# A change to a kernel

A Trainium2 kernel in raw Bass. Each change is traced through the code before it is run; then its result is given, and at the end why.

## The inputs

From the reference program:

~~~python
D_MODEL = 1024
BATCH = 1
SEQ = 1024
DEPTH = 1
MEM_LEN = 256
BRANCH_WIDTH = 512
N_BRANCHES = 5
GDN_HEADS = 4
GDN_HEAD_DIM = 128
GDN_CONV = 4
GDN_CHUNK = 64
CONF_WIDTH = 31
SWA_Q_HEADS = 8
SWA_KV_HEADS = 2
SWA_HEAD_DIM = 64
WINDOW = 128
REL_BUCKETS = 32
REL_MAX_DIST = 128
LRU_BLOCKS = 8
LRU_BLOCK_W = BRANCH_WIDTH // LRU_BLOCKS
LRU_CONV = 4
LRU_C = 8.0
XATTN_HEADS = 4
XATTN_HEAD_DIM = BRANCH_WIDTH // XATTN_HEADS
NORM_EPS = 1e-6
SPLIT_SIZES = (3 * BRANCH_WIDTH, BRANCH_WIDTH, GDN_HEADS, GDN_HEADS,
               2 * BRANCH_WIDTH, BRANCH_WIDTH,
               SWA_Q_HEADS * SWA_HEAD_DIM, 2 * SWA_KV_HEADS * SWA_HEAD_DIM, BRANCH_WIDTH,
               BRANCH_WIDTH, BRANCH_WIDTH,
               XATTN_HEADS * XATTN_HEAD_DIM, BRANCH_WIDTH,
               N_BRANCHES * D_MODEL)
IN_COLS = sum(SPLIT_SIZES)
_first_inputs = first_inputs
DEPTH_2 = 2
HEAD_DIM = 128
EPS = 1e-6
ROPE_THETA = 500000.0
ROT_DIM = HEAD_DIM // 4
N_MEM = 256
def setup_inputs(seed=0):
    out = dict(first_inputs(seed))
    for name, value in second_inputs(seed + 1).items():
        if name != "x":
            out[name + "_2"] = value
    return out
def setup_inputs(seed=0):
    import zlib
    import numpy as np
    out = dict(_drawn_inputs(seed))
    spreads = {}
    factors = {}
    for name, (base, spread) in spreads.items():
        noise = np.random.default_rng([zlib.crc32(name.encode()), seed]).standard_normal(out[name].shape)
        drawn = base * np.exp(spread * noise) if base else spread * noise
        out[name] = __import__('jax').numpy.asarray(drawn.astype(out[name].dtype))
    for name, factor in factors.items():
        out[name] = (out[name] * factor).astype(out[name].dtype)
    return out
~~~

## The kernel

This version passes the check below. Parts that the changes do not touch are left out, as marked.

~~~python
from contextlib import ExitStack
import numpy as np
import concourse.bass as bass
from concourse import mybir
F32 = mybir.dt.float32
F32R = mybir.dt.float32r
I32 = mybir.dt.int32
ACT = mybir.ActivationFunctionType
ALU = mybir.AluOpType
AX = mybir.AxisListType.X
P = 128
T = 1024
D = 1024
KD = D // P
HALF = 512
W = 512
MEM = 256
NEG = -1.0e30
EPS = 1e-6
C_AQKV, C_AZ, C_BA = 0, 1536, 2048
C_GLU, C_BZ = 2056, 3080
C_CQ, C_CKV, C_CZ = 3592, 4104, 4360
C_DX, C_DZ, C_EQ, C_EZ, C_GATE = 4872, 5384, 5896, 6408, 6920
C2_V, C2_X, C2_Q, C2_Z = 3072, 3584, 4096, 4608
# ... lines 25 to 31 stand in the diff
C_PACE = 1.3
D_PACE = 0.8
HEAD_PACE = 1.3
E_ATT_TIME = 90.0
AHEAD_PACE = 2.0
MEMORY_TILE = 3.3
def bucket_of(dist):
    n = np.maximum(dist, 0)
    exact = REL_BUCKETS // 2
    large = exact + (np.log(np.maximum(n, 1) / exact) / np.log(REL_MAX_DIST / exact)
                     * (REL_BUCKETS - exact)).astype(np.int32)
    return np.where(n < exact, n, np.minimum(large, REL_BUCKETS - 1))
def constant_parts():
    i = np.arange(P)[:, None]
    j = np.arange(P)[None, :]
    c = {}
    c["ident"] = (i == j)
# ... lines 49 to 51 left out
    for lv in range(NLEVEL):
        s = 1 << lv
        c[f"lev{lv}"] = ((i // (2 * s)) == (j // (2 * s))) & ((i // s) % 2 == 0) & ((j // s) % 2 == 1)
# ... lines 55 to 66 left out
def bias_parts():
# ... lines 68 to 72 left out
    mask = np.zeros((P, 384), np.float32)
    mask[:8] = np.where(ok, 0.0, NEG)
    flip = np.eye(P, dtype=np.float32)[::-1]
    return np.ascontiguousarray(np.concatenate([hot, mask, flip], axis=1))
# ... lines 77 to 85 left out
        self.sem, self.base = sem, base
    def nth(self, i):
        return self.base + i + 1
# ... lines 89 to 96 left out
    def take(self, name, n):
        sem = self.sem(name)
        base = self.next[name]
        self.next[name] = base + n
        return Event(sem, base)
class Run:
    def __init__(self, t0, n, src, nk):
        self.t0, self.n, self.src, self.nk = t0, n, src, nk
        self.pairs = n // 2
# ... lines 106 to 113 left out
def _hybrid(nc, ctx, A, out):
    def sb(name, shape, dt=F32):
        return ctx.enter_context(nc.sbuf_tensor(name, shape, dt))
    sig = Signals(nc, ctx)
    _, CAT, NCONST = constants()
# ... lines 119 to 126 left out
    acc = sb("acc", [P, KD, T])
# ... lines 128 to 135 left out
    ps = ctx.enter_context(nc.psum_tensor("ps", [P, 8, HALF], F32))
# ... lines 137 to 141 left out
    ident, ones = C("ident"), C("ones")
    def wt(j, half=None):
        return wrk[:, j, :] if half is None else wrk[:, j, half * HALF:(half + 1) * HALF]
    b_in = A["b_in"][0]
    segs = []
    def seg(name, ap):
        segs.append((name, ap))
# ... lines 149 to 171 left out
    for name, ap in segs:
        COL[name] = nrows
        n, done = ap.shape[0], 0
        while done < n:
            k = min(n - done, P - nrows % P)
            row_loads.append((nrows // P, nrows % P, k, ap[done:done + k]))
# ... lines 178 to 189 left out
    def run(pairs, src0, src1, nk0=KD, nk1=KD):
        nonlocal ntiles
        r = Run(ntiles, 2 * pairs, (src0, src1), (nk0, nk1))
        runs.append(r)
        ntiles += 2 * pairs
        return r
    def run_one(src):
        nonlocal ntiles
        r = Run(ntiles, 1, (src, None), (KD, KD))
        runs.append(r)
# ... lines 200 to 205 left out
    def tiles_of(w, first, step=P):
# ... lines 207 to 220 left out
    def section():
        sections.append({"dense": [], "aux": [], "side": []})
# ... lines 223 to 225 left out
    def stage(name, us=5.0, ahead=(), **fns):
        sections[-1][thread_now[0]].append((name, us, fns, ahead))
# ... lines 228 to 230 left out
        def link(self, ins):
            self.eng.wait_ge(self.sem, self.mark(ins))
# ... lines 233 to 280 left out
    def project(name, r, dst, bias=None, rhs=None, n=HALF, before=None, ready=None, pace=1.0):
        def f_pe(pe):
            return dense_run(pe, r, rhs or rhs_h, rhs or rhs_h, n, ready)
        def f_act(act):
            for j in range(r.n):
                for b in range(2):
# ... lines 287 to 290 left out
                    if bias is None:
                        nc.scalar.activation(dst(j, b), ps[:, b, 0:n], ACT.Copy).then_inc(dense_free[b], 1)
                    else:
                        nc.scalar.activation(dst(j, b), ps[:, b, 0:n], ACT.Identity,
# ... lines 295 to 300 left out
    def gate_z(name, r, o, bias, sz, yfirst=0, o_ready=None):
# ... lines 302 to 313 left out
        def f_dve(dve):
            ch = chains["dve"]
            for j in range(r.n):
                for b in range(2):
# ... lines 318 to 325 left out
                    nc.vector.tensor_tensor(lo, o(j, b), hi.bitcast(F32), ALU.subtract).then_inc(done.sem, 1)
        stage(name, dense_us(r), ("pe",), pe=f_pe, act=f_act, dve=f_dve)
        return done
    def merge(name, r, gate_bias, first, gt, y_ready, pace=1.0):
        done = sig.take("merged", 2 * r.pairs)
        def f_pe(pe):
            return dense_run(pe, r, rhs_h, rhs_y, ready=y_ready, ready_at=1)
        def f_act(act):
            for i in range(r.pairs):
# ... lines 335 to 341 left out
        def f_dve(dve):
            ch = chains["dve"]
            for i in range(r.pairs):
                for b in range(2):
# ... lines 346 to 348 left out
                    a = acc[:, i, b * HALF:(b + 1) * HALF]
# ... lines 350 to 415 left out
        stage(name, us, pe=f_pe, act=f_act_all, dve=f_dve)
    def split_emit(src, g, hi, lo, n, tmp=3, first=0):
        def emit(ch, k, b, root):
# ... lines 419 to 421 left out
            ch.link(nc.vector.tensor_tensor(lo(k, b), t, hi(k, b).bitcast(F32), ALU.subtract))
        return emit
    def acc_at(k, b):
        return acc[:, k, b * HALF:(b + 1) * HALF]
    SQ = 8
    class Roots:
        def __init__(self, name, bank, first, row):
# ... lines 429 to 434 left out
            self.spread = sig.take(name + "_spread", 2)
# ... lines 436 to 457 left out
        def to_columns(self, pe, b):
            pe.wait_ge(self.inverted.sem, self.inverted.nth(b))
            for c in range(4):
                mm = nc.tensor.matmul(ps[:, self.bank + b, c * P:(c + 1) * P],
                                      self.inverse[:, 4 * b + c:4 * b + c + 1].to_broadcast([P, P]), ident,
                                      start=True, stop=True)
            mm.then_inc(self.spread.sem, 1)
        def there(self, dve, b):
            dve.wait_ge(self.spread.sem, self.spread.nth(b))
# ... lines 467 to 507 left out
    class Parts:
        def __init__(self, g):
            self.g = g
            self.scaled = sig.take("h_scaled", 2 * KD)
# ... lines 512 to 517 left out
        def scale(self, dve, i, root):
            if i >= 8:
                dve.wait_ge(self.parted.sem, self.parted.nth(i - 8))
            nc.vector.scalar_tensor_tensor(self.kept(i), acc_at(i % KD, i // KD), col(self.g, i % KD), root, ALU.mult,
                                           ALU.mult).then_inc(self.scaled.sem, 1)
            if i >= 2:
                self.second(dve, i - 2)
        def round(self, act, i):
            act.wait_ge(self.scaled.sem, self.scaled.nth(i))
            nc.scalar.activation(self.of(h_hi, i), self.kept(i), ACT.Copy).then_inc(self.rounded.sem, 1)
        def second(self, dve, i):
            dve.wait_ge(self.rounded.sem, self.rounded.nth(i))
            nc.vector.tensor_tensor(self.of(h_lo, i), self.kept(i), self.of(h_hi, i).bitcast(F32),
                                    ALU.subtract).then_inc(self.parted.sem, 1)
    def part_ready(parted):
        return lambda pe, k, b: pe.wait_ge(parted.sem, parted.nth(b * KD + k))
    def head_norm(name, tile, n, scale, factor, sq=4, rs=6, us=80.0, ready=None):
# ... lines 535 to 538 left out
        N = 2 * n + 2
# ... lines 540 to 572 left out
        stage(name, us, pe=f_pe, act=f_act, dve=f_dve)
        return normed
    def conv(ch, tiles, dsts, taps, wcol, bcol=None):
# ... lines 576 to 592 left out
    def layer_norm(name, tile, nk, width, g, tmp, finish=None, us=50.0, ready=None, rooted=None):
# ... lines 594 to 599 left out
        scaled = sig.take("ln_scaled", 2 * nk)
# ... lines 601 to 617 left out
        def f_act(act):
# ... lines 619 to 632 left out
            if finish:
                for b in range(2):
                    for k in range(nk):
                        yield at(0.7, 0.3, b, k + 1)
                        act.wait_ge(scaled.sem, scaled.nth(b * nk + k))
                        finish(k, b).then_inc(finished.sem, 1)
        def f_dve(dve):
# ... lines 640 to 646 left out
            for b in range(2):
# ... lines 648 to 650 left out
                for k in range(nk):
                    yield at(0.7, 0.29, b, k)
                    nc.vector.scalar_tensor_tensor(tile(k, b), tile(k, b), g(k), wt(rs, b), ALU.mult,
                                                   ALU.mult).then_inc(scaled.sem, 1)
        stage(name, us, pe=f_pe, act=f_act, dve=f_dve)
        return finished
    def softplus(name, a, e, z, z2, q):
        s_e = sig.take("softplus_exp", 1)
        def f_act(act):
            ch = chains["act"]
            ch.link(nc.scalar.activation(e, a, ACT.Abs))
            nc.scalar.activation(e, e, ACT.Exp, scale=-1.0).then_inc(s_e.sem, 1)
# ... lines 663 to 675 left out
        stage(name, 6.0, act=f_act, dve=f_dve)
# ... lines 677 to 679 left out
    def attention(name, steps, width, scale, has_bias, normalize, spt, ptt, pv, take, sinks=None, stats=None, us=0):
        N = len(steps)
# ... lines 682 to 687 left out
        turned = sig.take("probs_turned", N)
# ... lines 689 to 691 left out
        S = ps[:, 2:4, :].rearrange("p a (u w) -> p (a u) w", w=256)
# ... lines 693 to 697 left out
        def f_pe(pe):
# ... lines 699 to 706 left out
            for n in range(N):
# ... lines 708 to 714 left out
                for u in range(4):
                    for kb in range(nkb):
                        mm = nc.tensor.transpose(PT[:, kb, u, :], SB[:, u, lo + kb * P:lo + (kb + 1) * P], ident)
                mm.then_inc(turned.sem, 1)
# ... lines 719 to 724 left out
        def f_act(act):
            for n in range(N):
                yield (n + 0.3) * per
                act.wait_ge(maxed.sem, maxed.nth(n))
                for u in range(4):
                    src = SB[:, u, lo:256] if has_bias else S[:, u, lo:256]
                    ins = nc.scalar.activation(SB[:, u, lo:256], src, ACT.Exp, bias=nmx[:, u:u + 1],
                                               scale=1.0 if has_bias else scale, accum_out=den[:, u:u + 1])
                if sinks is not None:
                    nc.scalar.activation(esk, esk, ACT.Exp).then_inc(expd.sem, 1)
# ... lines 735 to 737 left out
                act.wait_ge(turned.sem, turned.nth(n))
                if n >= 1:
                    act.wait_ge(mixed.sem, mixed.nth(n - 1))
                nc.scalar.activation(PB[:, 0:nkb], PT[:, 0:nkb], ACT.Copy).then_inc(pt_ready.sem, 1)
        def f_dve(dve):
# ... lines 743 to 746 left out
            for n in range(N):
                yield (n + 0.05) * per
                dve.wait_ge(scored.sem, scored.nth(n))
                if n >= 1:
                    dve.wait_ge(turned.sem, turned.nth(n - 1))
# ... lines 752 to 759 left out
                if sinks is not None:
                    ch.link(nc.vector.tensor_tensor(mx, mx, sinks(n), ALU.max))
                    ch.link(nc.vector.tensor_tensor(esk, sinks(n), mx, ALU.subtract))
# ... lines 763 to 786 left out
    def load(act, dst, src):
        nloads[0] += 1
        act.dma_start(dst, src).then_inc(loaded, 16)
# ... lines 790 to 809 left out
    gains = acc[:, 7, :]
# ... lines 811 to 813 left out
    def inputs_act(act):
        ch = chains["act"]
        def squares(n):
            act.wait_ge(x_loaded[n], 16)
            return nc.scalar.activation(acc[:, n % 4, :], wt(1 + n), ACT.Square, accum_out=x_squares[:, n:n + 1])
# ... lines 819 to 823 left out
        def rounded(n):
            act.wait_ge(x_turned.sem, x_turned.nth(n))
            nc.scalar.activation(h_hi[:, :, n * P:(n + 1) * P], x_in_turn(n), ACT.Copy).then_inc(x_rounded.sem, 1)
# ... lines 827 to 848 left out
    for table, row, k, ap in row_loads:
        dst = wt(0)[row:row + k, table * P:(table + 1) * P]
        small_loads.append((dst.rearrange("p (u j) -> p u j", u=2) if len(ap.shape) == 3 else dst, ap))
    small_loads.append((a_small, A["a_log"][0].partition_broadcast(P)))
    small_loads.append((dt_small, A["a_dt_bias"][0].partition_broadcast(P)))
    warm = small[:, 343:344]
    def inputs_pe(pe):
        pe.wait_ge(ident_loaded, 16)
        for n in range(NX):
            yield (0.2, 0.25, 0.3, 0.35, 0.5, 0.56, 0.62, 0.68)[n]
            if n == 4:
                pe.wait_ge(rows_in, 16 * len(small_loads))
                pe.wait_ge(x_parted.sem, x_parted.nth(1))
                for j, rows in enumerate(TABLE_ROWS):
                    mm = nc.tensor.transpose(ps[:, 4, j * P:j * P + rows], wt(0)[0:rows, j * P:(j + 1) * P],
                                             ident[0:rows, 0:rows])
# ... lines 865 to 869 left out
            for d in range(KD):
                mm = nc.tensor.transpose(x_in_turn(n)[:, d, :], wt(1 + n)[:, d * P:(d + 1) * P], ident)
            mm.then_inc(x_turned.sem, 1)
    def inputs_dve(dve):
        ch = chains["dve"]
        nc.vector.memset(warm, 1.0).then_inc(table_ready.sem, 1)
        dve.wait_ge(gain_loaded, 16)
        def second_part(n):
            dve.wait_ge(x_rounded.sem, x_rounded.nth(n))
            at = slice(n * P, (n + 1) * P)
            nc.vector.tensor_tensor(h_lo[:, :, at], x_in_turn(n), h_hi[:, :, at].bitcast(F32),
                                    ALU.subtract).then_inc(x_parted.sem, 1)
# ... lines 882 to 897 left out
    stage("inputs turned and normed", 40.0, pe=inputs_pe, act=inputs_act, dve=inputs_dve)
# ... lines 899 to 907 left out
    def send(act, dst, src, b):
        act.dma_start(dst, src).then_inc(away_done[b], 16)
# ... lines 910 to 913 left out
    def project_away(name, r, bias, func=None, pace=AHEAD_PACE):
# ... lines 915 to 918 left out
        def f_act(act):
            for j in range(r.n):
                for b in range(2):
# ... lines 922 to 925 left out
                    ins = nc.scalar.activation(wt(10, b), ps[:, b, :], f if bias or f != ACT.Identity else ACT.Copy,
# ... lines 927 to 932 left out
    def fetch(name, pairs, us=10.0, before=None):
        def f_act(act):
# ... lines 935 to 938 left out
            for tile, place in pairs:
# ... lines 940 to 942 left out
        stage(name, us, act=f_act)
# ... lines 944 to 953 left out
    def gate_stored(name, o, z_first, us=16.0):
        done = sig.take("y_done", 8)
        def f_dve(dve):
            ch = chains["dve"]
            for b in range(2):
                ngates[b] += 1
                for j in range(4):
# ... lines 961 to 966 left out
                    nc.vector.tensor_tensor(y_lo[:, j, b * HALF:(b + 1) * HALF], o(j, b), hi.bitcast(F32),
                                            ALU.subtract).then_inc(done.sem, 1)
        stage(name, us, dve=f_dve)
# ... lines 970 to 975 left out
    def a_tile(j, b=None):
        if j < 8:
            return acc[:, j, :] if b is None else acc_at(j, b)
# ... lines 979 to 992 left out
    def memory_kv(name, w_kv, which, first):
# ... lines 994 to 996 left out
        for kind in range(2):
# ... lines 998 to 1005 left out
            def f_act(act, r=r, kind=kind):
                for b in range(2):
                    room(act, b)
                for j in range(r.n):
                    yield (j + 1) / r.n
                    out_ready(act, r.t0 + j, 1)
                    for b in range(2):
                        nc.scalar.activation(wt(10)[:, j * MEM + b * P:j * MEM + (b + 1) * P],
                                             ps[:, j % 2, b * P:(b + 1) * P], ACT.Copy).then_inc(dense_free[b], 1)
# ... lines 1015 to 1029 left out
    for i in range(2):
        project_away("C q", run(1, lambda _, i=i: cq(i, 0), lambda _, i=i: cq(i, 1)),
# ... lines 1032 to 1040 left out
    beta_t = small[:, 0:64].rearrange("p (n h) -> p n h", h=8)
    g_t = small[:, 64:128].rearrange("p (n h) -> p n h", h=8)
    gc_t = small[:, 128:192].rearrange("p (n h) -> p n h", h=8)
    def ba_turn(pe):
# ... lines 1045 to 1047 left out
        for n in range(8):
            mm = nc.tensor.transpose(ps[:, 2, n * 8:n * 8 + 8], wt(10)[0:8, n * P:(n + 1) * P], ident[0:8, 0:8])
        mm.then_inc(logits_turned.sem, 1)
    stage("A turn", 10.0, pe=ba_turn)
    def ba_copy(dve):
        ch = chains["dve"]
        ch.link(nc.vector.tensor_copy(small[:, 0:64], ps[:, 2, 0:64]))
        nc.vector.tensor_tensor(g_t[:, :, 4:8], beta_t[:, :, 4:8],
                                dt_small.unsqueeze(1).to_broadcast([P, 8, 4]), ALU.add)
    stage("A turned", 3.0, dve=ba_copy)
    def ba_sig(act):
        nc.scalar.activation(beta_t[:, :, 0:4], beta_t[:, :, 0:4], ACT.Sigmoid)
        nc.scalar.activation(a_small, a_small, ACT.Exp)
# ... lines 1061 to 1063 left out
    def ba_decay(dve):
        nc.vector.scalar_tensor_tensor(g_t[:, :, 4:8], g_t[:, :, 4:8], -1.0,
                                       a_small.unsqueeze(1).to_broadcast([P, 8, 4]), ALU.mult, ALU.mult)
    def ba_sum(pe):
        nc.tensor.matmul(ps[:, 4, 0:32], C("upto"), g_t[:, :, 4:8], start=True, stop=True)
    def ba_sum_copy(dve):
        nc.vector.tensor_copy(gc_t[:, :, 4:8], ps[:, 4, 0:32].rearrange("p (n h) -> p n h", h=4))
    stage("A decay", 1.0, dve=ba_decay)
# ... lines 1072 to 1075 left out
    for which, (mem, g_mem) in enumerate(((A["mem"], "g_mem"), (A["mem_2"], "g_mem_2"))):
# ... lines 1077 to 1084 left out
        for part in range(2):
            def m_turn(pe, part=part):
                for j in range(2):
                    for k in range(4):
                        nc.tensor.transpose(ps[:, 6 + k // 2, (k % 2) * MEM + j * P:(k % 2) * MEM + (j + 1) * P],
                                            wt(6 + j)[:, (4 * part + k) * P:(4 * part + k + 1) * P], ident)
            def m_copy(dve, part=part):
                nc.vector.tensor_copy(wt(8 + part).rearrange("p (b m) -> p b m", m=HALF), ps[:, 6:8, :])
            stage("memory turned", 2.5, pe=m_turn)
# ... lines 1094 to 1106 left out
        ch = chains["dve"]
# ... lines 1108 to 1118 left out
            nc.vector.engine_nop().then_inc(conved.sem, 1)
    def a_silu(act):
        for j in range(12):
            yield (j // 2 + 0.85) / 7
            act.wait_ge(conved.sem, conved.nth(j // 2))
            nc.scalar.activation(a_tile(j), wt(4 + j % 2), ACT.Silu).then_inc(silued.sem, 1)
    stage("A conv", 147.0, dve=a_conv, act=a_silu)
    head_norm("A norm q k", a_tile, 8, 1.0, lambda j: P ** -0.5 if j < 4 else 1.0, sq=4, rs=5)
    def memories_wait(eng):
        eng.wait_ge(mem_normed.sem, mem_normed.nth(0))
    stage("memories done", 0.5, pe=memories_wait, act=memories_wait)
    def slot(j):
        return wrk[:, 4 + j // 2, (j % 2) * HALF:(j % 2 + 1) * HALF].rearrange("p (h c) -> p h c", h=4)
    LT, AT, BT, ZZ, TT, UU, VB, KBE, KDEC, ATT, ST, EG = (slot(j) for j in range(12))
    dk, eg, nbeg, ekd = (small[:, 200 + 4 * q:204 + 4 * q] for q in range(4))
    def four(b):
# ... lines 1135 to 1259 stand in the diff
                    nc.vector.tensor_copy(ST[:, h, :], four(2)[:, h, :])
# ... lines 1261 to 1267 stand in the diff
    on("aux")
    o_normed = head_norm("A norm out", a_tile, 4, 1.0 / P, lambda j: col("a_norm_g"), sq=8, rs=9, us=44.0)
    fetch("B glu", [(j, at_glu + j) for j in range(8)], 14.0)
    def b_mult(dve):
        for i in range(4):
            nc.vector.tensor_tensor(wt(i), wt(i), wt(4 + i), ALU.mult)
    stage("B gated", 6.0, dve=b_mult)
    def b_conv(dve):
        yield from conv(chains["dve"], [wt(i) for i in range(4)], [wt(4 + i) for i in range(4)], 31,
                        lambda tap, i: col("b_dw_w", tap * 4 + i), lambda i: col("b_dw_b", i))
    stage("B conv", 145.0, dve=b_conv)
    b_normed = layer_norm("B norm", lambda k, b: wt(4 + k, b), 4, W, lambda k: col("b_ln_g", k), (8, 9),
               lambda k, b: nc.scalar.activation(wt(4 + k, b), wt(4 + k, b), ACT.Silu, bias=col("b_ln_b", k)))
    on("dense")
    stage("first outputs normed", 8.0)
# ... lines 1283 to 1330 left out
    def c_v_pe(pe):
        for n in range(8):
            nc.tensor.transpose(ps[:, 4 + n // 4, (n % 4) * P:(n % 4 + 1) * P], wt(7)[:, n * P:(n + 1) * P], ident)
    def c_v_dve(dve):
        nc.vector.tensor_copy(wt(6), ps[:, 4:6, :].rearrange("p a w -> p (a w)"))
    stage("C v turned", 2.0, pe=c_v_pe)
    stage("C v copied", 2.0, dve=c_v_dve)
    def c_attention():
        bias = wrk[:, 8:10, :].rearrange("p a (h j) -> p (a h) j", h=4)
        steps, where = [], []
        for n in range(8):
            for K in range(2):
                units = []
                for t in range(4):
                    rows = slice(64 * K, 64 * K + 64)
                    q = wt(t)[rows, n * P:(n + 1) * P]
                    if n == 0:
                        units.append(Unit([(slice(P, 256), q, wt(4)[rows, 0:P])], bias[:, 4 * K + t, P:256], None))
                    else:
                        sc = [(slice(0, 256), q, wt(4)[rows, (n - 1) * P:(n + 1) * P])]
                        units.append(Unit(sc, bias[:, 4 * K + t, :], None))
                steps.append(units)
                where.append((n, K))
        return steps, where
    c_steps, c_where = c_attention()
    def c_run(name, steps, where, width):
        def pv(pe, s, dst, PB):
            n, K = where[s]
            rows = slice(64 * K, 64 * K + 64)
            blocks = [n] if width == P else [n - 1, n]
            for kb, blk in enumerate(blocks):
                mm = nc.tensor.matmul(dst[rows, :], wt(6)[:, blk * P + 64 * K:blk * P + 64 * K + 64],
                                      PB[:, kb, :, :], start=(kb == 0), stop=(kb == len(blocks) - 1))
            return mm
        def take(s, src):
            n, K = where[s]
            rows = slice(64 * K, 64 * K + 64)
            return nc.vector.tensor_copy(wrk[rows, 0:4, n * P:(n + 1) * P],
                                         src[rows, :].rearrange("p (h c) -> p h c", h=4))
# ... lines 1370 to 1376 left out
    for i in range(2):
        r = run(1, lambda _, i=i: cz(i, 0), lambda _, i=i: cz(i, 1))
        c_done.append(gate_z("C z", r, lambda j, b, i=i: wt(2 * i + j, b), lambda j, i=i: col("b_cz", 2 * i + j),
# ... lines 1380 to 1390 left out
        ch = chains["dve"]
# ... lines 1392 to 1410 left out
    for i in range(4):
        def dc(dve, i=i):
            if i == 0:
                dve.wait_ge(c_gated.sem, c_gated.nth(0))
            yield from conv(chains["dve"], [wt(4 + i)], [wt(8)], 4, lambda tap, _: col("d_conv_w", tap * 4 + i),
                            lambda _: col("d_conv_b", i))
# ... lines 1417 to 1423 left out
        def dg_act(act, i=i):
# ... lines 1425 to 1429 left out
            nc.scalar.activation(wt(2), wt(0), ACT.Exp, scale=small[:, 324 + i:325 + i])
# ... lines 1431 to 1456 left out
    def memory_attention(tag, q, kt, vt, spt, ptt, us=0):
        q = q if callable(q) else lambda h, first=q: wt(first + h)
        def v_turn(pe):
            for m in range(2):
                for h in range(4):
                    nc.tensor.transpose(ps[:, 6 + m, h * P:(h + 1) * P],
                                        wt(vt)[:, h * MEM + m * P:h * MEM + (m + 1) * P], ident)
        def v_copy(act):
            for m in range(2):
                nc.scalar.activation(wt(vt, m), ps[:, 6 + m, :], ACT.Copy)
        stage(tag + " values turned", 1.0, pe=v_turn)
        stage(tag + " values turned", 1.5, act=v_copy)
        kv = wt(kt).rearrange("p (h m) -> p h m", m=MEM)
        v_t = wt(vt).rearrange("p (m c) -> p m c", m=2)
        steps = [[Unit([(slice(0, 256), q(h)[:, (4 * s4 + u) * P:(4 * s4 + u + 1) * P], kv[:, h, :])],
                       None, None) for u in range(4)] for h in range(4) for s4 in range(2)]
        def pv(pe, s, dst, PB):
            h = s // 2
            for kb in range(2):
                mm = nc.tensor.matmul(dst, v_t[:, kb, h * P:(h + 1) * P], PB[:, kb, :, :],
                                      start=(kb == 0), stop=(kb == 1))
            return mm
        def take(s, src):
            return nc.vector.tensor_copy(q(s // 2)[:, (s % 2) * HALF:(s % 2 + 1) * HALF], src)
# ... lines 1481 to 1526 left out
        ch = chains["dve"]
        ch.link(nc.vector.tensor_copy(wt(6)[0:32, :], wt(4).bitcast(I32)[0:32, :]))
        nc.vector.tensor_scalar(wt(6)[0:32, :], wt(6)[0:32, :], C("rope")[0:32, 0:1], None, ALU.mult)
    def r_dve(dve):
        ch = chains["dve"]
        a, n, m = wt(6)[0:32, :], wt(7)[0:32, :], wt(8)[0:32, :]
        for k, (dst, quarter) in enumerate(((9, 0.0), (4, 0.25))):
            yield k / 2
            d = wt(dst)[0:32, :]
# ... lines 1536 to 1574 left out
    def round_acc(act):
        for i in range(2 * KD):
            if i % KD == 0:
                act.wait_ge(merged.sem, merged.nth(i // KD))
            nc.scalar.activation(half_of(h_hi, i), half_of(acc, i), ACT.Copy).then_inc(merged_rounded.sem, 1)
    def part_acc(dve):
        for b in range(2):
            dve.drain().then_inc(merged.sem, 1)
        for i in range(2 * KD):
            dve.wait_ge(merged_rounded.sem, merged_rounded.nth(i))
            nc.vector.tensor_tensor(half_of(h_lo, i), half_of(acc, i), half_of(h_hi, i).bitcast(F32),
                                    ALU.subtract).then_inc(merged_parted.sem, 1)
# ... lines 1587 to 1605 left out
    def x_back_pe(pe):
        pe.wait_ge(x_again, 16 * NX)
        for n in range(NX):
# ... lines 1609 to 1611 left out
            for d in range(KD):
                mm = nc.tensor.transpose(ps[:, 4 + 2 * (n % 2) + d // 4, (d % 4) * P:(d % 4 + 1) * P],
                                         wt(n)[:, d * P:(d + 1) * P], ident)
            mm.then_inc(xb_turned.sem, 1)
    def x_back_dve(dve):
        for n in range(NX):
            yield (n + 0.7) / NX
            dve.wait_ge(xb_turned.sem, xb_turned.nth(n))
            for half, dst in enumerate((y_spare_hi, y_spare)):
                ins = nc.vector.tensor_copy(dst[:, :, n * P:(n + 1) * P],
# ... lines 1622 to 1624 left out
    stage("x turned back", 45.0, pe=x_back_pe, dve=x_back_dve)
# ... lines 1626 to 1650 left out
        ch = chains["dve"]
# ... lines 1652 to 1674 left out
    def spill(act):
        act.wait_ge(post_added.sem, post_added.nth(2 * KD - 1))
        act.dma_start(x_fm.rearrange("k p t -> p k t"), acc[:]).then_inc(x_stored, 16)
# ... lines 1678 to 1686 left out
    def head_tile(h, j):
        return acc[:, j, :] if h % 2 == 0 else wt(j)
# ... lines 1689 to 1695 left out
    def project_head(h, pace=1.0, ready=None):
# ... lines 1697 to 1702 left out
        def f_act(act):
            for j in range(6):
                g, tile = j // 2, head_tile(h, j // 2 + 3 * (j % 2))
                for b in range(2):
                    yield when(r_qk, j, b)
                    out_ready(act, r_qk.t0 + j, b)
                    dst, src = tile[:, b * HALF:(b + 1) * HALF], ps[:, b, :]
                    if g == 2:
                        dst = tile.rearrange("p (r i) -> p i r", r=16)[:, 32 * b:32 * b + 32, :]
                        src = src.rearrange("p (i r) -> p i r", r=16)
                    nc.scalar.activation(dst, src, ACT.Copy).then_inc(dense_free[b], 1)
# ... lines 1714 to 1748 left out
    v_tok = acc[:, 7, :]
    def dilated_group(h, g):
# ... lines 1751 to 1755 left out
        def vt_pe(pe):
            pe.wait_ge(rope_done.sem, rope_done.nth(h))
            for u in range(8):
                nc.tensor.transpose(ps[:, 2 + u // 4, (u % 4) * P:(u % 4 + 1) * P],
                                    queries(wt(7) if g == 2 else v_t, g, u), ident)
        def vt_act(act):
            nc.scalar.activation(v_tok, ps[:, 2:4, :].rearrange("p a w -> p (a w)"), ACT.Copy)
        stage("v turned", 2.5, pe=vt_pe)
        stage("v copied", 2.0, act=vt_act)
        steps = []
        for s in range(2):
            units = []
            for u in range(4 * s, 4 * s + 4):
                q, k = queries(q_t, g, u), queries(k_t, g, u)
                if g == 2:
                    units.append(Unit([(slice(P, 256), q, k)], C("pair"), None))
# ... lines 1772 to 1774 left out
                units.append(Unit([(slice(0, P), q, before), (slice(P, 256), q, k)],
                                  C("bandfirst") if first else C("band"), None))
            steps.append(units)
        width = P if g == 2 else 256
        def pv(pe, s, dst, PB):
            for u4 in range(4):
# ... lines 1781 to 1783 left out
                for kb, blk in enumerate(blocks):
                    mm = nc.tensor.matmul(dst[:, u4 * P:(u4 + 1) * P], v_tok[:, blk * P:(blk + 1) * P],
                                          PB[:, kb, u4, :], start=(kb == 0), stop=(kb == len(blocks) - 1))
            return mm
        def take(s, src):
            if g == 0:
                return nc.vector.tensor_copy(q_t[:, s * HALF:(s + 1) * HALF], src)
            if g == 1:
                return nc.vector.tensor_copy(token_view(q_t, 1)[:, 2 * s:2 * s + 2],
                                             src.rearrange("p (r n i) -> p r n i", r=2, n=2))
            return nc.vector.tensor_copy(by_residue(q_t)[:, 8 * s:8 * s + 8, :],
                                         src.rearrange("p (r i) -> p r i", r=8))
        attention(f"dilated {g}", steps, width, P ** -0.5, True, False, 7, 8, pv, take,
                  stats=lambda s: (st_m[:, g, 4 * s:4 * s + 4], st_d[:, g, 4 * s:4 * s + 4]), us=ATT_TIME)
    def dilated_join(h, r_z):
# ... lines 1799 to 1801 left out
        def spread(pe, which):
            for g in range(3):
                yield g / 3
                for u in range(8):
                    nc.tensor.matmul(ps[:, 2 + 2 * g + u // 4, (u % 4) * P:(u % 4 + 1) * P],
                                     which[:, g, u:u + 1].to_broadcast([P, P]), ident, start=True, stop=True)
# ... lines 1808 to 1820 left out
        def m_act(act):
            for g in range(3):
                for cut in parts(g):
                    nc.scalar.activation(cut(tok(wgt[g], g)), cut(grouped(g)), ACT.Copy)
        def m_dve(dve):
# ... lines 1826 to 1828 left out
            for g in range(3):
                nc.vector.tensor_tensor(wgt[g], wgt[g], tmp, ALU.subtract)
        def w_act(act):
            for g in range(3):
                nc.scalar.activation(wgt[g], wgt[g], ACT.Exp)
# ... lines 1834 to 1843 left out
        def o_dve(dve):
# ... lines 1845 to 1862 left out
            nc.vector.tensor_tensor(y_lo[:, h, :], out_t[0], y_hi[:, h, :].bitcast(F32), ALU.subtract)
# ... lines 1864 to 1920 left out
    def p_dve(dve):
        ch = chains["dve"]
        for i in range(4):
# ... lines 1924 to 1927 left out
            for lv in range(i + 1):
                dst = wt((8, 10)[lv % 2])
# ... lines 1930 to 2030 left out
    def s_dve(dve):
# ... lines 2032 to 2057 left out
    def g_act(act):
        for g in range(8):
# ... lines 2060 to 2063 left out
            nc.scalar.activation(wt(8), ps[:, 2:4, :].rearrange("p a w -> p (a w)"), ACT.Copy).then_inc(vcopied.sem, 1)
# ... lines 2065 to 2123 left out
    def turned(n):
# ... lines 2125 to 2134 left out
        ch = chains["act"]
# ... lines 2136 to 2148 left out
        ch = chains["dve"]
# ... lines 2150 to 2155 left out
    stage_done = {(t, e): sig.sem(f"{t}_{e}_stage_done") for t in ("dense", "aux", "side") for e in engines}
    done_before = {k: 0 for k in stage_done}
    plans = []
    for sec in sections:
        plan = {}
        for t, row in sec.items():
            start, plan[t] = 0.0, []
            for name, us, fns, ahead in row:
                waits = {e: done_before[t, e] for e in engines}
                plan[t].append((start, us, fns, ahead, waits))
# ... lines 2166 to 2192 left out
    def _(sp):
        def load_tile(slot_, nk, src):
# ... lines 2195 to 2198 left out
            for u, piece in enumerate(pieces):
                dst = w_raw[:, slot_, 0:nk, 64 * u:64 * u + 64] if kind == "columns" else \
                    w_raw[64 * u:64 * u + 64, slot_, 0:nk, :]
                sp.dma_start(dst, piece).then_inc(raw_loaded[slot_], 16)
        def small_inputs():
            for dst, src in small_loads:
                sp.dma_start(dst, src).then_inc(rows_in, 16)
# ... lines 2206 to 2225 left out
    def _(pool):
# ... lines 2227 to 2258 left out
    def _(act):
        play("act", act)
    @block.vector
    def _(dve):
# ... lines 2263 to 2266 left out
    def _(pe):
# ... lines 2268 to 2276 left out
    A = {k: nc.dram_tensor(f"in_{k}", v.shape, mybir.dt.from_np(v.dtype), kind="ExternalInput").ap()
         for k, v in arrays.items()}
# ... lines 2279 to 2282 left out
~~~

## The check

Each version is built for the chip and then run in the instruction-level simulator with its race detector on. The run must end, and the outputs must be finite and agree with the reference within bounds. A version can fail by a data race, a semaphore race, a deadlock, NaN or inf, wrong values, a read of memory that it has not written, or a refusal by the build. The simulator fills memory that was never written with NaN and refuses most reads of bytes that still belong to an earlier tile.

## Change 1, to the kernel above

~~~diff
--- before.py
+++ after.py
@@ -25,7 +25,7 @@
 C3_U, C3_V, C3_Q, C3_Z = 0, 1024, 2048, 2560
 REL_BUCKETS, REL_MAX_DIST, WINDOW = 32, 128, 128
 NLEVEL = 7
-CHUNK_TIME = 70.0
+CHUNK_TIME = 52.0
 ATT_TIME = 20.0
 A_PACE = 0.6
 B_PACE = 1.85
@@ -1135,125 +1135,166 @@
         return ps[:, b, :].rearrange("p (h c) -> p h c", h=4)
     def all4(m):
         return m.unsqueeze(1).to_broadcast([P, 4, P])
-    NPE, NACT, NDVE = 2 + 2 * NLEVEL, 3 + NLEVEL, 4 + 2 * NLEVEL
-    gdn_pe = sig.take("gdn_pe", 8 * NPE)
-    gdn_act = sig.take("gdn_act", 8 * NACT)
-    gdn_dve = sig.take("gdn_dve", 8 * NDVE)
     L = NLEVEL
-    lev_at = lambda lv: (9 + 4 * (lv - 1)) / 40
+    PE_STEPS = ["spread", "kk", "kq", "turned"]
+    ACT_STEPS = ["eg", "decays", "scaled"]
+    DVE_STEPS = ["decay logs", "nbeg", "mask 0", "u 0", "t 0", "mask 1", "att"]
+    for lv in range(1, L):
+        PE_STEPS += [f"p1 {lv} {p}" for p in range(2)]
+        ACT_STEPS += [f"z {lv} {p}" for p in range(2)]
+        if lv < L - 1:
+            DVE_STEPS.append(f"mask {lv + 1}")
+        for p in range(2):
+            if lv < L - 1:
+                PE_STEPS.append(f"p3 {lv} {p}")
+                DVE_STEPS.append(f"t {lv} {p}")
+            PE_STEPS.append(f"p4 {lv} {p}")
+            DVE_STEPS.append(f"u {lv} {p}")
+    PE_STEPS += ["p6 0", "p6 1", "p5 0", "p5 1"]
+    ACT_STEPS += [f"z {L} 0", f"z {L} 1"]
+    DVE_STEPS += ["v 0", "v 1"]
+    gdn_pe = sig.take("gdn_pe", 8 * len(PE_STEPS))
+    gdn_act = sig.take("gdn_act", 8 * len(ACT_STEPS))
+    gdn_dve = sig.take("gdn_dve", 8 * len(DVE_STEPS))
+    lev_at = lambda lv: (9 + 6 * (lv - 1)) / 52
+    def products(dst, lhsT, rhs, heads=range(4)):
+        for h in heads:
+            mm = nc.tensor.matmul(four(dst)[:, h, :], lhsT(h), rhs(h), start=True, stop=True)
+        return mm
+    def first_products(pe, n):
+        c = slice(n * P, (n + 1) * P)
+        products(4, lambda h: gc_t[:, n, 4 + h:5 + h].to_broadcast([P, P]), lambda h: ident)
+        products(5, lambda h: beta_t[:, n, h:h + 1].to_broadcast([P, P]), lambda h: ident).then_inc(gdn_pe.sem, 1)
+        for h in range(4):
+            nc.tensor.transpose(four(3)[:, h, :], wt(h)[:, c], ident)
+        products(7, lambda h: acc[:, 4 + h, c], lambda h: acc[:, 4 + h, c]).then_inc(gdn_pe.sem, 1)
     def delta_chunk(n):
         c = slice(n * P, (n + 1) * P)
-        step_pe = lambda i: (gdn_pe.sem, gdn_pe.nth(n * NPE + i))
-        step_act = lambda i: (gdn_act.sem, gdn_act.nth(n * NACT + i))
-        step_dve = lambda i: (gdn_dve.sem, gdn_dve.nth(n * NDVE + i))
+        step_pe = lambda s: (gdn_pe.sem, gdn_pe.nth(n * len(PE_STEPS) + PE_STEPS.index(s)))
+        step_act = lambda s: (gdn_act.sem, gdn_act.nth(n * len(ACT_STEPS) + ACT_STEPS.index(s)))
+        step_dve = lambda s: (gdn_dve.sem, gdn_dve.nth(n * len(DVE_STEPS) + DVE_STEPS.index(s)))
+        pairs = [(p, slice(2 * p, 2 * p + 2), range(2 * p, 2 * p + 2)) for p in range(2)]
         def f_pe(pe):
-            def products(dst, lhsT, rhs):
-                for h in range(4):
-                    mm = nc.tensor.matmul(four(dst)[:, h, :], lhsT(h), rhs(h), start=True, stop=True)
-                return mm
             for h in range(4):
                 nc.tensor.transpose(four(2)[:, h, :], acc[:, 4 + h, c], ident)
-                nc.tensor.transpose(four(3)[:, h, :], wt(h)[:, c], ident)
-            products(4, lambda h: gc_t[:, n, 4 + h:5 + h].to_broadcast([P, P]), lambda h: ident)
-            products(5, lambda h: beta_t[:, n, h:h + 1].to_broadcast([P, P]), lambda h: ident)
-            products(6, lambda h: acc[:, 4 + h, c], lambda h: acc[:, 4 + h, c])
-            products(7, lambda h: acc[:, 4 + h, c], lambda h: acc[:, h, c]).then_inc(gdn_pe.sem, 1)
-            yield 6 / 40
-            pe.wait_ge(*step_dve(3))
-            pe.wait_ge(*step_act(2))
+            products(6, lambda h: acc[:, 4 + h, c], lambda h: acc[:, h, c]).then_inc(gdn_pe.sem, 1)
+            yield 5 / 52
+            pe.wait_ge(*step_dve("mask 0"))
             for h in range(4):
-                mm = nc.tensor.transpose(four(2)[:, h, :], BT[:, h, :], ident)
+                mm = nc.tensor.transpose(four(5)[:, h, :], BT[:, h, :], ident)
             mm.then_inc(gdn_pe.sem, 1)
             for lv in range(1, L):
                 yield lev_at(lv)
-                pe.wait_ge(*step_dve(3 + 2 * lv))
-                products(2, lambda h: BT[:, h, :], lambda h: TT[:, h, :]).then_inc(gdn_pe.sem, 1)
-                yield lev_at(lv) + 2 / 40
-                pe.wait_ge(*step_act(2 + lv))
-                if lv < L - 1:
-                    products(3, lambda h: UU[:, h, :], lambda h: ZZ[:, h, :])
-                products(4, lambda h: ZZ[:, h, :], lambda h: UU[:, h, :]).then_inc(gdn_pe.sem, 1)
-            yield 33 / 40
-            pe.wait_ge(*step_dve(2 + 2 * L))
-            products(6, lambda h: KBE[:, h, :], lambda h: UU[:, h, :]).then_inc(gdn_pe.sem, 1)
-            yield 35 / 40
-            pe.wait_ge(*step_act(2 + L))
-            for h in range(4):
-                mm = nc.tensor.matmul(four(5)[:, h, :], UU[:, h, :], VB[:, h, :], start=True, stop=(n == 0))
-                if n > 0:
-                    mm = nc.tensor.matmul(four(5)[:, h, :], ZZ[:, h, :], ST[:, h, :], start=False, stop=True)
-            mm.then_inc(gdn_pe.sem, 1)
-            yield 37 / 40
-            pe.wait_ge(*step_dve(3 + 2 * L))
-            for h in range(4):
-                if n > 0:
-                    nc.tensor.matmul(four(7)[:, h, :], ST[:, h, :], acc[:, h, c], start=True, stop=False)
-                nc.tensor.matmul(four(7)[:, h, :], TT[:, h, :], ATT[:, h, :], start=(n == 0), stop=True)
-            products(2, lambda h: KDEC[:, h, :], lambda h: TT[:, h, :])
+                pe.wait_ge(*step_dve(f"mask {lv}"))
+                if lv == 1:
+                    pe.wait_ge(*step_act("scaled"))
+                    pe.wait_ge(*step_dve("t 0"))
+                for p, _, heads in pairs:
+                    if lv > 1:
+                        pe.wait_ge(*step_dve(f"t {lv - 1} {p}"))
+                    products(2 + p, lambda h: BT[:, h, :], lambda h: TT[:, h, :], heads).then_inc(gdn_pe.sem, 1)
+                yield lev_at(lv) + 2.5 / 52
+                for p, _, heads in pairs:
+                    pe.wait_ge(*step_act(f"z {lv} {p}"))
+                    pe.wait_ge(*step_dve(f"u {lv - 1} {p}" if lv > 1 else "u 0"))
+                    if lv == 1 and p == 0:
+                        pe.wait_ge(*step_dve("att"))
+                    if lv < L - 1:
+                        products(4 + p, lambda h: UU[:, h, :], lambda h: ZZ[:, h, :], heads).then_inc(gdn_pe.sem, 1)
+                    products(6 + p, lambda h: ZZ[:, h, :], lambda h: UU[:, h, :], heads).then_inc(gdn_pe.sem, 1)
+            yield 45 / 52
+            for p, _, heads in pairs:
+                pe.wait_ge(*step_dve(f"u {L - 1} {p}"))
+                products(2 + p, lambda h: KBE[:, h, :], lambda h: UU[:, h, :], heads).then_inc(gdn_pe.sem, 1)
+            yield 47 / 52
+            for p, _, heads in pairs:
+                pe.wait_ge(*step_act(f"z {L} {p}"))
+                for h in heads:
+                    mm = nc.tensor.matmul(four(4 + p)[:, h, :], UU[:, h, :], VB[:, h, :], start=True, stop=(n == 0))
+                    if n > 0:
+                        mm = nc.tensor.matmul(four(4 + p)[:, h, :], ZZ[:, h, :], ST[:, h, :], start=False, stop=True)
+                mm.then_inc(gdn_pe.sem, 1)
+            yield 50 / 52
+            for p, _, heads in pairs:
+                pe.wait_ge(*step_dve(f"v {p}"))
+                for h in heads:
+                    if n > 0:
+                        nc.tensor.matmul(four(6)[:, h, :], ST[:, h, :], acc[:, h, c], start=True, stop=False)
+                    nc.tensor.matmul(four(6)[:, h, :], TT[:, h, :], ATT[:, h, :], start=(n == 0), stop=True)
+                products(2, lambda h: KDEC[:, h, :], lambda h: TT[:, h, :], heads)
         def f_act(act):
-            yield 2 / 40
-            act.wait_ge(*step_pe(0))
-            nc.scalar.activation(EG, four(4), ACT.Exp)
             nc.scalar.activation(eg, gc_t[:, n, 4:8], ACT.Exp).then_inc(gdn_act.sem, 1)
-            yield 4 / 40
-            act.wait_ge(*step_dve(0))
+            yield 1.5 / 52
+            act.wait_ge(*step_dve("decay logs"))
             nc.scalar.activation(ekd, dk, ACT.Exp)
             nc.scalar.activation(LT, LT, ACT.Exp).then_inc(gdn_act.sem, 1)
-            act.wait_ge(*step_act(1))
-            yield 5 / 40
-            act.wait_ge(*step_dve(1))
+            nc.scalar.activation(EG, four(4), ACT.Exp)
+            yield 2.5 / 52
+            act.wait_ge(*step_pe("kq"))
+            act.wait_ge(*step_act("decays"))
+            act.wait_ge(*step_dve("nbeg"))
             for h in range(4):
                 nc.scalar.activation(VB[:, h, :], four(3)[:, h, :], ACT.Copy, scale=beta_t[:, n, h:h + 1])
                 nc.scalar.activation(KBE[:, h, :], four(2)[:, h, :], ACT.Copy, scale=nbeg[:, h:h + 1])
                 ins = nc.scalar.activation(KDEC[:, h, :], four(2)[:, h, :], ACT.Copy, scale=ekd[:, h:h + 1])
             ins.then_inc(gdn_act.sem, 1)
-            for lv in range(1, L):
-                yield lev_at(lv) + 1 / 40
-                act.wait_ge(*step_pe(2 * lv))
-                nc.scalar.activation(ZZ, four(2), ACT.Copy).then_inc(gdn_act.sem, 1)
-            yield 34 / 40
-            act.wait_ge(*step_pe(2 * L))
-            nc.scalar.activation(ZZ, four(6), ACT.Copy).then_inc(gdn_act.sem, 1)
+            for lv in range(1, L + 1):
+                yield (lev_at(lv) if lv < L else 45 / 52) + 1 / 52
+                for p, two, _ in pairs:
+                    act.wait_ge(*step_pe(f"p1 {lv} {p}" if lv < L else f"p6 {p}"))
+                    nc.scalar.activation(ZZ[:, two, :], four(2 + p)[:, two, :],
+                                         ACT.Copy).then_inc(gdn_act.sem, 1)
         def f_dve(dve):
             ch = chains["dve"]
-            yield 3 / 40
-            dve.wait_ge(*step_pe(0))
-            dve.wait_ge(*step_act(0))
+            dve.wait_ge(*step_pe("spread"))
             for h in range(4):
                 nc.vector.scalar_tensor_tensor(LT[:, h, :], four(4)[:, h, :], gc_t[:, n, 4 + h:5 + h],
                                                C("negafter"), ALU.subtract, ALU.add)
             nc.vector.tensor_tensor(dk, four(4)[:, :, P - 1], gc_t[:, n, 4:8], ALU.subtract).then_inc(gdn_dve.sem, 1)
+            yield 1.5 / 52
+            dve.wait_ge(*step_act("eg"))
             nc.vector.scalar_tensor_tensor(nbeg, eg, -1.0, beta_t[:, n, 0:4], ALU.mult,
                                            ALU.mult).then_inc(gdn_dve.sem, 1)
-            ch.link(nc.vector.tensor_tensor(acc[:, 0:4, c], acc[:, 0:4, c], EG, ALU.mult))
-            yield 5 / 40
-            dve.wait_ge(*step_act(1))
-            ch.link(nc.vector.tensor_tensor(AT, four(6), LT, ALU.mult))
+            yield 2.5 / 52
+            dve.wait_ge(*step_pe("kk"))
+            dve.wait_ge(*step_act("decays"))
+            ch.link(nc.vector.tensor_tensor(AT, four(7), LT, ALU.mult))
             ch.link(nc.vector.tensor_tensor(AT, AT, four(5), ALU.mult))
-            nc.vector.tensor_tensor(ATT, four(7), LT, ALU.mult).then_inc(gdn_dve.sem, 1)
             nc.vector.tensor_tensor(BT, AT, all4(C("lev0")), ALU.mult).then_inc(gdn_dve.sem, 1)
-            dve.wait_ge(*step_dve(3))
-            ch.link(nc.vector.tensor_tensor(UU, all4(ident), BT, ALU.subtract))
-            yield 7 / 40
-            dve.wait_ge(*step_pe(1))
-            nc.vector.tensor_tensor(TT, all4(ident), four(2), ALU.subtract).then_inc(gdn_dve.sem, 1)
+            dve.wait_ge(*step_dve("mask 0"))
+            nc.vector.tensor_tensor(UU, all4(ident), BT, ALU.subtract).then_inc(gdn_dve.sem, 1)
+            yield 6.5 / 52
+            dve.wait_ge(*step_pe("turned"))
+            nc.vector.tensor_tensor(TT, all4(ident), four(5), ALU.subtract).then_inc(gdn_dve.sem, 1)
+            dve.wait_ge(*step_dve("u 0"))
             nc.vector.tensor_tensor(BT, AT, all4(C("lev1")), ALU.mult).then_inc(gdn_dve.sem, 1)
+            dve.wait_ge(*step_pe("kq"))
+            nc.vector.tensor_tensor(ATT, four(6), LT, ALU.mult).then_inc(gdn_dve.sem, 1)
+            dve.wait_ge(*step_act("scaled"))
+            nc.vector.tensor_tensor(acc[:, 0:4, c], acc[:, 0:4, c], EG, ALU.mult)
             for lv in range(1, L):
                 if lv < L - 1:
-                    yield lev_at(lv) + 1 / 40
-                    dve.wait_ge(*step_pe(2 * lv))
+                    yield lev_at(lv) + 1.5 / 52
+                    dve.wait_ge(*step_pe(f"p1 {lv} 1"))
                     nc.vector.tensor_tensor(BT, AT, all4(C(f"lev{lv + 1}")), ALU.mult).then_inc(gdn_dve.sem, 1)
-                yield lev_at(lv) + 3 / 40
-                dve.wait_ge(*step_pe(2 * lv + 1))
-                if lv < L - 1:
-                    nc.vector.tensor_tensor(TT, TT, four(3), ALU.subtract)
-                nc.vector.tensor_tensor(UU, UU, four(4), ALU.subtract).then_inc(gdn_dve.sem, 1)
-            yield 36 / 40
-            dve.wait_ge(*step_pe(2 * L + 1))
-            nc.vector.tensor_copy(TT, four(5)).then_inc(gdn_dve.sem, 1)
+                yield lev_at(lv) + 3.5 / 52
+                for p, two, _ in pairs:
+                    if lv < L - 1:
+                        dve.wait_ge(*step_pe(f"p3 {lv} {p}"))
+                        nc.vector.tensor_tensor(TT[:, two, :], TT[:, two, :], four(4 + p)[:, two, :],
+                                                ALU.subtract).then_inc(gdn_dve.sem, 1)
+                    dve.wait_ge(*step_pe(f"p4 {lv} {p}"))
+                    nc.vector.tensor_tensor(UU[:, two, :], UU[:, two, :], four(6 + p)[:, two, :],
+                                            ALU.subtract).then_inc(gdn_dve.sem, 1)
+            yield 48.5 / 52
+            for p, two, _ in pairs:
+                dve.wait_ge(*step_pe(f"p5 {p}"))
+                nc.vector.tensor_copy(TT[:, two, :], four(4 + p)[:, two, :]).then_inc(gdn_dve.sem, 1)
+        if n == 0:
+            stage("A chunk 0 first products", 4.0, pe=lambda pe: first_products(pe, 0))
         stage(f"A chunk {n}", CHUNK_TIME, pe=f_pe, act=f_act, dve=f_dve)
         def s_act(act):
-            nc.scalar.activation(acc[:, 0:4, c], four(7), ACT.Copy)
+            nc.scalar.activation(acc[:, 0:4, c], four(6), ACT.Copy)
         def s_dve(dve):
             for h in range(4):
                 if n == 0:
@@ -1261,7 +1302,8 @@
                 else:
                     nc.vector.scalar_tensor_tensor(ST[:, h, :], ST[:, h, :], EG[:, h, P - 1:P],
                                                    four(2)[:, h, :], ALU.mult, ALU.add)
-        stage(f"A chunk {n} state", 2.0, act=s_act, dve=s_dve)
+        more = {"pe": lambda pe: first_products(pe, n + 1)} if n < 7 else {}
+        stage(f"A chunk {n} state", 4.0, act=s_act, dve=s_dve, **more)
     for n in range(8):
         delta_chunk(n)
     section()
~~~

### Trace

1. Hunks in order.
- `CHUNK_TIME` goes from 70.0 to 52.0, which affects only the merge times of the threads.
- The GDN block gets named step lists and three new `take` sizes. `first_products` writes banks 4, 5, 3, 7. The per-level work is split into pairs of heads over banks 2/3, 4/5, 6/7. `f_act` and `f_dve` are reordered. A stage "A chunk 0 first products" is added.
- `s_act` reads bank 6 instead of 7. The state stage takes 4.0 and carries `first_products(pe, n + 1)` for n < 7.

2. Do the step lists match the order of the increments?
- PE emits spread, kk (`first_products`), kq, turned. For lv=1 it emits p1 1 0, p1 1 1, p3 1 0, p4 1 0, p3 1 1, p4 1 1. At lv=6 there is no p3. Then come p6 0, p6 1, p5 0, p5 1. The count is 4+5·6+4+4=42, and the list is built in the same order.
- ACT emits eg, decays, scaled, then 7·2 z: 17, as listed.
- DVE emits decay logs, nbeg, mask 0, u 0, t 0, mask 1, att (7). Levels 1..5 each give mask lv+1, t 0, u 0, t 1, u 1 (25). Level 6 gives u, u, then v, v: 36. The list appends in that order.
- spread and kk of chunk n+1 are issued in state stage n, after p5 1 of chunk n. Their values are (n+1)·42+1 and +2, so the numbering holds for n=0, 3 and 7. At n=7 no extra pair is issued, so the total is 8·42=336, equal to the take.

3. Can `first_products(n+1)` collide with the state stage beside it?
- ACT reads bank 6 and writes `acc[:, 0:4, c]`. DVE reads bank 2, `EG` and `ST`.
- PE writes 4, 5, 3, 7 and reads `gc_t`, `beta_t`, `wt(h)`, `acc[:, 4 + h, ...]`. Banks and tiles are disjoint.
- The former readers of those banks (v on 4 and 5, z L 1 on 3, u 6 1 on 7) lie in the chunk stage. Each stage records `waits = {e: done_before[t, e] for e in engines}` and no `ahead` is given. The emitting lines of `play` are left out; the printed record orders them.
- For chunk 0 the stage stands after "memories done", so the earlier use of banks 6, 7 and `wt(6)`.. is over.

4. Chunk start. PE writes banks 2 and 6 (kq) while DVE reads bank 4 for `LT` and `dk`. Could ACT read bank 4 at the same time for `EG`? ACT first does `act.wait_ge(*step_dve("decay logs"))`, and that increment sits on `dk`, the last DVE read of bank 4 there. The two reads do not overlap. ACT order is eg, ekd, LT (decays), EG. In the chunk stage DVE needs EG only at `acc * EG`, after `step_act("scaled")`; ACT is strict FIFO per the Trainium skill's PSUM page, and scaled lies behind EG.

5. ACT's scaling reads banks 3 and 2, `ekd`, `nbeg`. It waits kq (bank 2, and bank 3 issued earlier on PE, whose matmuls complete in program order), its own decays, and nbeg. Every operand has a writer and a wait.

6. DVE first part.
- AT reads bank 7 after kk and LT after decays, is linked, then is multiplied by bank 5 and linked. Each instruction has one PSUM input, so the rule against two PSUM inputs is respected.
- BT increments mask 0, is waited, then UU reads it.
- "turned" now writes bank 5. Its old reader, the second AT product, precedes mask 0, which PE waits. TT reads bank 5 after turned.
- mask 1 overwrites BT: PE's transposes are finished by turned, and UU's read by the wait on u 0.
- ATT reads bank 6 after kq. The q multiply follows kq, so the score product saw unscaled q, as in the old order.

7. Level 1, by hand.
- PE waits mask 1, scaled and t 0, then writes banks 2 and 3. Their ACT readers ended at scaled.
- z 1 0 copies bank 2, heads 0..1, after p1 1 0, while PE writes bank 3: another bank.
- p3 1 0 writes bank 4. Is the EG read over? PE waits z 1 0, later on ACT than EG.
- p4 1 0 writes bank 6 after att.
- p3 1 1 writes bank 5; t 0 was waited. p4 1 1 writes bank 7; AT's read preceded t 0.

8. Middle trip, lv=3.
- DVE's mask 4 waits p1 3 1, so both pairs have read BT.
- PE at level 4 waits mask 4, then t 3 p before each pair. Bank 2+p was released by z 3 p, waited at level 3.
- p3 4 p waits z 4 p and u 3 p. Bank 4+p was released by t 3 p, and bank 6+p by u 3 p.
- Is TT's in-place subtraction a bare same-engine read-after-write, which the VectorE page warns of? t 3 p is waited by PE before p1 4 p, and DVE waits p3 4 p before touching TT again. UU runs the same way through u 3 p and p4 4 p.
- ZZ is overwritten by z 4 p only after p1 4 p, and PE issued that after p3/p4 3 p.

9. Last level and tail.
- lv=6 waits t 5 p, which exists since 5 < 6. lev6 comes from mask 6 at lv=5. No mask 7 is asked for.
- p6 p waits u 6 p and writes bank 2+p, free after z 6 p. z 7 p waits p6 p.
- p5 p writes bank 4+p, last read by t 5 p. Each head's start is followed at once by its own accumulate, so clearing the bank's bits harms no open group.
- v p overwrites TT, whose last PE reader p1 6 p is older.
- The output products go to bank 6, whose last reader is u 6 0, ahead of v 0. KDEC products go to bank 2, read last by z 7 0, which PE waited. While PE writes 6 and 2 for pair 0, DVE reads bank 5 for v 1. The accumulating heads in bank 6 are closed one by one.
- `s_act` reads bank 6, matching the new destination.

10. Could the merged queues deadlock? Times in 52nds: eg 0, decay logs 0, decays 1.5, nbeg 1.5, scaled 2.5, mask 0 2.5, turned 5, t 0/att 6.5, p1 9, z 10, mask 2 10.5, p3/p4 11.5, t/u 12.5, next p1 15. For lv=6: 39, 40, 41.5, 42.5. Tail: p6 45, z 7 46, p5 47, v 48.5, output 50. Every wait points to a strictly earlier time, or to an earlier item on its own queue. Merging with dense work by time builds no cycle from these. The shorter total, 4+8·56=452 against 576, ends right before `section()`, so no later stage of that thread in the section moves ahead of a producer.

11. Remaining places. `heads=range(4)` supplies the default; lambdas over `h` are consumed inside `products`. `n` is an argument of `delta_chunk`, so the state lambda holds its own value. `eg`, `dk` and `EG` are rewritten only in the next chunk stage, after the state stage that reads `EG[:, h, P - 1:P]`. Half-tile views `[:, two, :]` keep 128 partitions and one PSUM bank. No SBUF is added.

12. Weighing. No fault was found. The riskiest new access is the early write of banks 3, 4, 5 and 7 during the state stage. It is closed by `nc.scalar.activation(acc[:, 0:4, c], four(6), ACT.Copy)` reading bank 6, with the stage waits behind it. The residual risk is in the unseen `play` code and the altered merge times. The forecast is a pass.

Verdict before the run: it passes the check (chance of passing: 87 in 100).

### Result

The version passed the check. It also gave the right result on a Trainium2 chip.

## Why change 1 passed

A near version failed with a data race:

~~~text
PsumBankConflict: PSUM bank conflict (core 0): Activation READ(ps) and the earlier DVE READ(ps) both use PSUM bank 4, partitions 0-31, and nothing orders them: the earlier instruction is DVE instruction #235 and engine Activation is only synchronized with DVE instructions through #234.
[cut]
~~~

From that version to this one (the hunks that bear on the fault; 8 others are left out):

~~~diff
--- before.py
+++ after.py
@@ -1218,10 +1220,8 @@
                 for h in heads:
                     if n > 0:
-                        nc.tensor.matmul(four(7)[:, h, :], ST[:, h, :], acc[:, h, c], start=True, stop=False)
-                    nc.tensor.matmul(four(7)[:, h, :], TT[:, h, :], ATT[:, h, :], start=(n == 0), stop=True)
+                        nc.tensor.matmul(four(6)[:, h, :], ST[:, h, :], acc[:, h, c], start=True, stop=False)
+                    nc.tensor.matmul(four(6)[:, h, :], TT[:, h, :], ATT[:, h, :], start=(n == 0), stop=True)
                 products(2, lambda h: KDEC[:, h, :], lambda h: TT[:, h, :], heads)
         def f_act(act):
-            act.wait_ge(*step_pe("spread"))
-            nc.scalar.activation(EG, four(4), ACT.Exp)
             nc.scalar.activation(eg, gc_t[:, n, 4:8], ACT.Exp).then_inc(gdn_act.sem, 1)
             yield 1.5 / 52
@@ -1229,4 +1229,5 @@
             nc.scalar.activation(ekd, dk, ACT.Exp)
             nc.scalar.activation(LT, LT, ACT.Exp).then_inc(gdn_act.sem, 1)
+            nc.scalar.activation(EG, four(4), ACT.Exp)
             yield 2.5 / 52
             act.wait_ge(*step_pe("kq"))
~~~

The easiest place to break is bank 4 at the chunk start. DVE reads `four(4)` for `LT` and `dk`, and ACT reads it for `EG`. Per the PSUM skill page, two engines must not use one bank and quadrant at once, reads included.

Here ACT first passes `act.wait_ge(*step_dve("decay logs"))`. That increment sits on `dk`, the last DVE read of bank 4 until level 1. Only then does ACT issue `nc.scalar.activation(EG, four(4), ACT.Exp)`. DVE's later use of `EG` waits for "scaled", which lies behind it on ACT.

The near version waited only for PE ("spread") before the same `EG` read, and DVE waited for the same PE step. Nothing ordered the two readers. The message says so: ACT and DVE both READ bank 4, and ACT is synchronized with DVE only through #234, not #235. The DVE side is likely one of the `LT` or `dk` reads. In the kernel before the change, `dve.wait_ge(*step_act(0))` put DVE's reads behind ACT's.

Within the levels and the tail of a chunk, each write to 2+p, 4+p or 6+p follows a wait that covers that bank's last reader. The writes of `first_products` for chunk 0 to banks 3, 4 and 5, and those at the chunk start, rest on the stage waits, whose code is left out. No failing run is shown for a conflict in the other banks.

The trace in hindsight. The forecast was right. Step 4 decided it: it asked whether ACT could read bank 4 with DVE, and closed it with the wait on "decay logs", whose increment is on `dk`. That is the pair the near version's message shows. The counts 42, 17, 36 and 336, and the times 452 against 576, recount correctly. Steps 3 and 10 rested on the left-out `play` code for the order between stages; the pass settles this for the simulated program, and the chip run gave right results. Step 12 named the state-stage writes as the riskiest access, while the near version broke at bank 4.

To carry over. When reads of one PSUM bank and quadrant by ScalarE and VectorE are reordered or a wait between them is dropped, check that one engine waits, directly or through other waits, on an increment attached to the other's last read of that bank or to a later compute instruction or drain of that engine; both waiting on the matmul is not enough.
